# A change to a kernel

A Trainium2 kernel in raw Bass. Each change is traced through the code before it is run; then its result is given, and at the end why.

## The inputs

From the reference program:

~~~python
D_MODEL = 1024
BATCH = 1
SEQ = 256
DEPTH = 2
D_MIX = D_MODEL
GROUP_W = D_MIX // 4
ROPE_THETA = 500000.0
NORM_EPS = 1e-6
Q_BLOCK = 128
NEG = -1e30
FORCE = 1e4
F32 = jnp.float32
MLA_HEADS = 4
MLA_NOPE = 64
MLA_ROPE = 32
MLA_V = GROUP_W // MLA_HEADS
MLA_Q_RANK = 192
MLA_KV_RANK = 128
NSA_HEADS = 4
NSA_HD = GROUP_W // NSA_HEADS
NSA_ROT = NSA_HD // 4
CMP_STRIDE = 16
CMP_LEN = 2 * CMP_STRIDE
SEL_LEN = 64
SEL_TOPN = 16
WINDOW = 512
LRU_W = GROUP_W
LRU_BLOCKS = 4
LRU_BW = LRU_W // LRU_BLOCKS
LRU_C = 8.0
CONV_W = 4
SSD_HEADS = 4
SSD_HD = GROUP_W // SSD_HEADS
SSD_GROUPS = 2
SSD_STATE = 128
SSD_CHUNK = 128
SSD_DI = SSD_HEADS * SSD_HD
SSD_XBC = SSD_DI + 2 * SSD_GROUPS * SSD_STATE
MLA_COLS = MLA_Q_RANK + MLA_KV_RANK + MLA_ROPE
NSA_COLS = NSA_HEADS * NSA_HD + 6 * NSA_HD + 3 * NSA_HEADS
LRU_COLS = 2 * LRU_W
SSD_COLS = SSD_DI + SSD_XBC + SSD_HEADS
IN_COLS = MLA_COLS + NSA_COLS + LRU_COLS + SSD_COLS
D_FF = 3584
N_EXPERTS = 8
TOP_K = 2
~~~

The reference program's inputs, by name, type and shape:

~~~text
x: float32 [1, 256, 1024]
positions: int32 [256]
norm_mix: float32 [2, 1024]
w_in: float32 [2, 1024, 2544]
mla_q_norm: float32 [2, 192]
mla_w_uq: float32 [2, 192, 384]
mla_kv_norm: float32 [2, 128]
mla_w_ukv: float32 [2, 128, 512]
nsa_cmp_pe: float32 [2, 2, 32, 64]
nsa_w_cmp: float32 [2, 2, 2048, 64]
lru_conv_w: float32 [2, 4, 256]
lru_conv_b: float32 [2, 256]
lru_w_gate: float32 [2, 2, 4, 64, 64]
lru_b_gate: float32 [2, 2, 256]
lru_lambda: float32 [2, 256]
ssd_conv_w: float32 [2, 4, 768]
ssd_conv_b: float32 [2, 768]
ssd_dt_bias: float32 [2, 4]
ssd_a_log: float32 [2, 4]
ssd_d: float32 [2, 4]
group_norm: float32 [2, 4, 256]
w_out: float32 [2, 1024, 1024]
norm_ffn: float32 [2, 1024]
ffn_w_gate: float32 [1, 1024, 3584]
ffn_w_up: float32 [1, 1024, 3584]
ffn_w_down: float32 [1, 3584, 1024]
moe_router: float32 [1, 1024, 8]
moe_w_gate: float32 [1, 8, 1024, 3584]
moe_w_up: float32 [1, 8, 1024, 3584]
moe_w_down: float32 [1, 8, 3584, 1024]
norm_final: float32 [1024]
~~~

## The kernel

This version passes the check below. Parts that the changes do not touch are left out, as marked.

~~~python
from contextlib import ExitStack
import numpy as np
import concourse.bass as bass
from concourse import mybir
F32 = mybir.dt.float32
F32R = mybir.dt.float32r
I32 = mybir.dt.int32
U32 = mybir.dt.uint32
ALU = mybir.AluOpType
ACT = mybir.ActivationFunctionType
AX = mybir.AxisListType
P = 128
# ... lines 13 to 23 left out
FC = 512
# ... lines 25 to 27 left out
def trunk(nc, x, positions, norm_mix, w_in, mla_q_norm, mla_w_uq, mla_kv_norm, mla_w_ukv, nsa_cmp_pe,
# ... lines 29 to 32 left out
    S = x.shape[1]
    L = norm_mix.shape[0]
    TB = S // P
    KT = D // P
    FF = ffn_w_gate.shape[2]
    NCH = FF // FC
    FT = FC // P
# ... lines 40 to 52 left out
    MIX_SLOTS, FFN_SLOTS = 14, 6 * NCH
# ... lines 54 to 59 left out
    with ctx:
        def sb(name, shape, dt=F32):
            return ctx.enter_context(nc.sbuf_tensor(name, shape, dt))
        def sem(name):
            return ctx.enter_context(nc.semaphore(name))
# ... lines 65 to 137 left out
        hidT_hi = parts("hidT_hi", 2, FT * P)
        hidT_lo = parts("hidT_lo", 2, FT * P)
# ... lines 140 to 226 left out
        hot = take(2, TB, NE)
        sel = take(TB, NE)
        gatew = take(TB, NE)
        rank1 = take(TB, NE)
        rank = take(TB, JT)
        jgate = take(TB, JT)
        cnt = take(NE)
        ovf = take(NE)
        ovpos = take(NE)
        in_job = take(NE)
        prod8 = take(TB, NE)
        steer_f = take(4)
        topi = sb("topi", [P, TB, 8], U32)
        steer = sb("steer", [1, 4], I32)
        row_from = sb("row_from", [P, 1], U32)
        row_to = sb("row_to", [P, 1], U32)
        normed_rows = nc.dram_tensor("normed_rows", [S, D], F32, kind="Internal").ap()
        sum_rows = nc.dram_tensor("sum_rows", [S + P, D], F32, kind="Internal").ap()
        banks = [ctx.enter_context(nc.psum_tensor(f"bank{i}", [P, 512], F32)) for i in range(8)]
        slot_full = [sem(f"slot_full{i}") for i in range(RING)]
        x_in = [sem(f"x_in{tb}") for tb in range(TB)]
        prow_in, mixw_in, misc_in = sem("prow_in"), sem("mixw_in"), sem("misc_in")
        first_in, first_hi = sem("first_in"), sem("first_hi")
        late_in = sem("late_in")
        pos_in, prow_zero, lru_w_zero = sem("pos_in"), sem("prow_zero"), sem("lru_w_zero")
        consts_ready, inv_ready = sem("consts_ready"), sem("inv_ready")
        pool_chain, dve_chain, act_chain = sem("pool_chain"), sem("dve_chain"), sem("act_chain")
        for_dve, dve_took = sem("for_dve"), sem("dve_took")
        for_act, act_took = sem("for_act"), sem("act_took")
        lam_args, lam_logs, half_b_ready = sem("lam_args"), sem("lam_logs"), sem("half_b_ready")
        rope_args, trig_ready = sem("rope_args"), sem("trig_ready")
        ms_ready, rstd_ready = sem("ms_ready"), sem("rstd_ready")
        hn_ready, proj_done = sem("hn_ready"), sem("proj_done")
        yT_hi_ready, yT_lo_ready = sem("yT_hi_ready"), sem("yT_lo_ready")
# ... lines 261 to 266 stand in the diff
        ym_ready = sem("ym_ready")
        lru_root, lru_diag, lru_rows = sem("lru_root"), sem("lru_diag"), sem("lru_rows")
        o_ready, yn_ready, yT_ready = sem("o_ready"), sem("yn_ready"), sem("yT_ready")
        lru_conv, ssd_conv = sem("lru_conv"), sem("ssd_conv")
        lru_vec, lru_act, ssd_vec, ssd_act = sem("lru_vec"), sem("lru_act"), sem("ssd_vec"), sem("ssd_act")
        hi_ready, lo_ready, units_used = sem("hi_ready"), sem("lo_ready"), sem("units_used")
        hT_hi_ready, ident_ready = sem("hT_hi_ready"), sem("ident_ready")
        mix_in, rdiag_ready = sem("mix_in"), sem("rdiag_ready")
        par_turned, par_taken = sem("par_turned"), sem("par_taken")
        silu_done, hid_ready, hidT_done = sem("silu_done"), sem("hid_ready"), sem("hidT_done")
        hidT_hi_ready, hidT_lo_ready = sem("hidT_hi_ready"), sem("hidT_lo_ready")
        route_logits, route_diff, route_exp = sem("route_logits"), sem("route_diff"), sem("route_exp")
        sel_ready, ranks_done, steer_ready = sem("sel_ready"), sem("ranks_done"), sem("steer_ready")
        pick_ready, slotv_done, from_ready = sem("pick_ready"), sem("slotv_done"), sem("from_ready")
        slotv_took, to_part = sem("slotv_took"), sem("to_part")
        to_ready, hn_stored, sums_stored = sem("to_ready"), sem("hn_stored"), sem("sums_stored")
        xg_in, y_added = sem("xg_in"), sem("y_added")
        sums_in = [sem(f"sums_in{tb}") for tb in range(TB)]
        xg_done, xg_ready = sem("xg_done"), sem("xg_ready")
        xT_hi_ready, xT_lo_ready = sem("xT_hi_ready"), sem("xT_lo_ready")
        y_ready, tok_at_ready, pickT_ready = sem("y_ready"), sem("tok_at_ready"), sem("pickT_ready")
        comb_done, comb_took = sem("comb_done"), sem("comb_took")
        half_added, raw_turned = sem("half_added"), sem("raw_turned")
        raw_act, raw_dve, router_ready = sem("raw_act"), sem("raw_dve"), sem("router_ready")
        pick0_ready, xg0_done, xg0_took = sem("pick0_ready"), sem("xg0_done"), sem("xg0_took")
        x0_hi, x0_lo = sem("x0_hi"), sem("x0_lo")
        hn1_ready = sem("hn1_ready")
        out_ready, out_stored = [sem(f"out_ready{tb}") for tb in range(TB)], sem("out_stored")
        last_hi, last_lo, last_done, last_added = sem("last_hi"), sem("last_lo"), sem("last_done"), sem("last_added")
        PR, n = {}, 0
        for name, rows in (("mix", 8), ("ffn", 8), ("grp", 8), ("lcw", 8), ("lcb", 2), ("lbg", 4), ("lam", 2),
                           ("scw", 24), ("scb", 6), ("kvn", 1), ("qn", 2)):
            PR[name] = n
            n += rows
# ... lines 301 to 314 left out
        for c in range(NCH + 1):
            if c < NCH:
# ... lines 317 to 321 left out
        DENSE = NCH * TB
# ... lines 323 to 327 left out
        def at_down(c, h):
            return AT["down", c] + h
# ... lines 330 to 335 left out
        def _(pe):
            gave = [0, 0]
            def bank(who):
# ... lines 339 to 342 left out
                elif who == 1 and k == 3:
# ... lines 344 to 386 left out
                for l in range(L):
                    pe.transpose(b_par[:, l * P:(l + 1) * P], prow[:, l, :], ident[:, :])
                for l in range(L):
                    for c in range(2):
                        at = 2 * P + (2 * l + c) * (CLEN // 2)
                        mm = pe.transpose(b_par[:, at:at + CLEN // 2], pe_row[:, l, c, :],
                                          ident[0:CLEN // 2, 0:CLEN // 2])
                mm.then_inc(par_turned, 1)
            def products3(o, x_hi, x_lo, w, start, stop, low):
                if low:
                    return pe.matmul(o, x_hi, w, start=False, stop=stop)
                pe.matmul(o, x_hi, w, start=start, stop=False)
                return pe.matmul(o, x_lo, w, start=False, stop=False)
            def parts_of(u0, base, at, low):
                if low:
                    pe.wait_ge(lo_ready, u0 + (at + 1))
                elif isinstance(u0, int) and u0 + at == 0:
                    pe.wait_ge(first_hi, 1)
                else:
                    pe.wait_ge(hi_ready, u0 + (at + 1))
                return (w_lo if low else w_hi)[:, (base + at) % SPLIT, :]
            def ffn(n, base, x_hi, x_lo, u0, s0, more=None, first=False):
                def project(bank0, c, h, at):
                    for low in (False, True):
                        w = parts_of(u0, base, at, low).rearrange("p (k n) -> p k n", k=4)
                        for i in range(n):
                            for k in range(4):
                                t = slice(i * P, (i + 1) * P)
                                if n == TB and bank0 == 0 and c == 0 and i == 0 and k % 2 == 0 and not low:
                                    pe.wait_ge(dve_took, mark["raw", 1] + 2 * h + k // 2 + 1)
                                if first and bank0 == 0 and c == 0 and k % 2 == 0 and not low:
                                    pe.wait_ge(x0_lo, 2 * h + k // 2 + 1)
                                mm = products3(banks[bank0 + (c * n + i) % 2][:, :], x_hi[:, 4 * h + k, t],
                                               x_lo[:, 4 * h + k, t], w[:, k, :], h == 0 and k == 0,
# ... lines 421 to 427 stand in the diff
                        else [(i, low, (0, 1)) for low in (False, True) for i in range(n)]
                    for i, low, halves in order:
                        w = parts_of(u0, base, at_down(c, h), low).rearrange("p (f n) -> p f n", f=2)
                        v = (c * n + i) % 2
                        for half in halves:
                            for f in range(2):
                                t = slice((2 * h + f) * P, (2 * h + f + 1) * P)
                                mm = products3(banks[4 + 2 * i + half][:, :], hidT_hi[:, v, t],
                                               hidT_lo[:, v, t], w[:, f, half * 512:(half + 1) * 512],
                                               c == 0 and h == 0 and f == 0, last and f == 1, low)
                        if n == TB and last and low and (i, halves) != (n - 1, (1,)):
                            mm.then_inc(proj_done, 1)
                        if n == 1 and last and low and halves == (0,):
                            mm.then_inc(half_made, 1)
                    mm.then_inc(units_used, 1)
                def turn_hid(c):
                    for i in range(n):
                        v = (c * n + i) % 2
                        pe.wait_ge(hid_ready, s0 + (c * n + i + 1))
                        for f in range(FT):
                            mm = pe.transpose(banks[2 + v][:, f * P:(f + 1) * P], hid[:, v, f * P:(f + 1) * P],
                                              ident[:, :])
                        mm.then_inc(hidT_done, 1)
                for c in range(NCH):
                    if n == TB and c >= 1:
                        pe.wait_ge(silu_done, s0 + n * c)
                    project(0, c, 0, at_gate(c, 0))
                    if c >= 1:
                        turn_hid(c - 1)
                    project(0, c, 1, at_gate(c, 1))
                    if n == TB and c >= 1:
                        pe.wait_ge(hidT_lo_ready, s0 + n * c)
                    elif n == 1:
                        pe.wait_ge(hidT_lo_ready, s0 + max(c - 1, 0))
                    project(2, c, 0, at_up(c, 0))
                    project(2, c, 1, at_up(c, 1))
                    if more is not None:
# ... lines 465 to 475 stand in the diff
                if l > 0:
                    turn_sums(2 * l)
                p = BASE_MIX[l]
                (qtok, kcat, xb, xbc, qT, kT, nqT, kswT, kcT, ckv, nacs, cvals, cin, xtok, xdt, dec1, kvT2,
                 dec0) = mix_bufs[l]
                def by_token(p, n, first):
                    b = [bank(1), bank(1)]
                    for h in range(2):
                        for low in (False, True):
                            w = parts_of(p, p, h, low).rearrange("p (k n) -> p k n", k=4)
                            opening = p == 0 and h == 0 and not low
                            for ks in ((0, 1), (2, 3)) if opening else (range(4),):
                                if opening and 2 in ks:
                                    pe.wait_ge(hi_ready, 1)
                                for tb in range(TB):
                                    t = slice(tb * P, (tb + 1) * P)
                                    for k in ks:
                                        if first and tb == 0 and k % 2 == 0 and not low:
                                            pe.wait_ge(dve_took, mark["raw", 2 * l] + 2 * h + k // 2 + 1)
                                        mm = products3(b[tb][:, 0:n], hT_hi[:, 4 * h + k, t], hT_lo[:, 4 * h + k, t],
                                                       w[:, k, 0:n], h == 0 and k == 0, h == 1 and k == 3, low)
                                    if h == 1 and low and tb == 0:
                                        give(mm, 1)
                        mm.then_inc(units_used, 1)
                        if p == 0 and h == 0:
                            turn_parameters()
                    filled_by[1].append((units_used, p + 2))
                def by_channel(p, who, z=False, between=None):
                    b = [bank(who) for _ in range(4)]
                    for h in range(2):
                        if h == 1 and between is not None:
                            between()
                        for low in (False, True):
                            w = parts_of(p, p, h, low).rearrange("p (k n) -> p k n", k=4)
                            for i in range(4):
                                for k in range(4):
                                    start, stop = h == 0 and k == 0, h == 1 and k == 3
                                    if z and i >= 2:
                                        t = slice((i - 2) * P, (i - 1) * P)
# ... lines 515 to 524 left out
                        mm.then_inc(units_used, 1)
                    filled_by[who].append((units_used, p + 2))
# ... lines 527 to 575 left out
                for c in range(2):
                    for tb in range(TB):
                        v = utok[:, tb, KV0 + c * HD:KV0 + (c + 1) * HD]
                        t = slice(c * S + tb * P, c * S + (tb + 1) * P)
# ... lines 580 to 765 left out
                def project_output(i):
# ... lines 767 to 775 left out
                    for tb, low, halves in order:
# ... lines 777 to 781 left out
                        for half in halves:
                            for k in range(2):
                                kk, t = 2 * i + k, slice(tb * P, (tb + 1) * P)
# ... lines 785 to 789 left out
                    mm.then_inc(units_used, 1)
# ... lines 791 to 888 left out
            def job(j, u0, s0, spilled=None):
                first = isinstance(j, int) and j == 0
                def more(c):
                    if first and c == 1:
# ... lines 893 to 911 left out
                if not first:
                    pe.wait_ge(xT_lo_ready, j + 1)
                ffn(1, BASE_FFN[1], xT_hi, xT_lo, u0, s0, more, first)
            job(0, BASE_FFN[1], DENSE)
            with pe.Fori(0, NE - 2) as e:
                job(e + 1, e * FFN_SLOTS + (BASE_FFN[1] + FFN_SLOTS), e * NCH + (DENSE + NCH))
            pe.wait_ge(steer_ready, 1)
            novf_r = pe.value_load(steer[0:1, 3:4], min_val=0, max_val=3)
            job(NE - 1, (NE - 1) * FFN_SLOTS + BASE_FFN[1], (NE - 1) * NCH + DENSE)
            with pe.Fori(0, 3) as o:
                pe.matmul(banks[0][:, 0:2 * P], ident[:, :], cbias[:, :], start=True, stop=True)
                with pe.If(novf_r > o):
                    job(o + NE, o * FFN_SLOTS + (BASE_FFN[1] + NE * FFN_SLOTS), o * NCH + (DENSE + NE * NCH), o)
# ... lines 925 to 934 left out
        def _(sp):
# ... lines 936 to 1017 left out
            for half in range(2):
                cols = slice(half * 512, (half + 1) * 512)
# ... lines 1020 to 1144 left out
        def _(act):
# ... lines 1146 to 1166 left out
            act.activation(stat[:, 3:4], ident[:, 0:1], ACT.Copy)
# ... lines 1168 to 1170 left out
            def split(p, dmas=1, n=512):
                fills[p % RING] += 16 * dmas
                act.wait_ge(slot_full[p % RING], fills[p % RING])
                if p >= SPLIT:
                    act.wait_ge(units_used, p - SPLIT + 1)
                dst = w_hi[:, p % SPLIT, :].rearrange("p (k n) -> p k n", k=4)
                act.activation(dst[:, :, 0:n], slot_k(p)[:, :, 0:n], ACT.Copy).then_inc(hi_ready, 1)
            def split_first():
                fills[0] += 16
                act.wait_ge(first_in, 16)
                act.activation(w_hi[:, 0, 0:4 * UA // 2], slot(0)[:, 0:4 * UA // 2], ACT.Copy).then_inc(first_hi, 1)
                act.wait_ge(slot_full[0], fills[0])
                act.activation(w_hi[:, 0, 4 * UA // 2:], slot(0)[:, 4 * UA // 2:], ACT.Copy).then_inc(hi_ready, 1)
            def split_turned(norm, groups=range(4)):
                l, which = divmod(norm, 2)
                c0 = PR["ffn" if which else "mix"]
                for g in groups:
                    n = mark["raw", norm] + g
                    act.wait_ge(*filled_by[0][n])
                    for k in range(2):
                        hi = act.activation(hT_hi[:, 2 * g + k, :], banks[n % 4][:, k * S:(k + 1) * S], ACT.Copy,
                                            scale=par[:, l, c0 + 2 * g + k:c0 + 2 * g + k + 1])
                    hi.then_inc(hT_hi_ready, 1)
            def ffn(n, base, u0, s0, fill0, filled0, ahead, more=None):
                landed = [0] * RING
                def split(at):
                    i = (base + at) % RING
                    landed[i] += 16
                    if at < ahead:
                        return
                    act.wait_ge(slot_full[i], fill0 + (filled0[i] + landed[i]))
                    act.wait_ge(units_used, u0 + (at - SPLIT + 1))
                    act.activation(w_hi[:, (base + at) % SPLIT, :], ring[:, i, :], ACT.Copy).then_inc(hi_ready, 1)
                def turned(c):
                    for i in range(n):
# ... lines 1206 to 1211 stand in the diff
                    if c == 0 and more is not None:
                        more()
                    split(at_up(c, 0))
                    if c >= 1:
                        turned(c - 1)
                    split(at_up(c, 1))
                    act.wait_ge(units_used, u0 + (at_gate(c, 1) + 1))
                    if c == 0 and n == TB:
                        act.wait_ge(rstd_ready, 8)
                    for i in range(n):
                        v = (c * n + i) % 2
                        if n == TB:
                            act.activation(sgate[:, v, :], banks[v][:, :], ACT.Silu, scale=rstd[:, 16 + i:17 + i])\
                                .then_inc(silu_done, 1)
                        else:
                            act.activation(sgate[:, v, :], banks[v][:, :], ACT.Silu).then_inc(silu_done, 1)
                    if c >= 1:
# ... lines 1229 to 1236 stand in the diff
                 dec0) = mix_bufs[l]
                if l == 0:
                    act.wait_ge(dve_took, 1)
                    split_turned(0, (0, 1))
                    split_first()
                    split_turned(0, (2, 3))
                    split(p + 1)
                    for tb in range(TB):
                        mean_square(0, tb, xres[:, tb, :], D, hn[:, tb, :])
                else:
                    split(p)
                    split(p + 1)
                    split_turned(2 * l)
                    for tb in range(TB):
                        act.wait_ge(half_added, 4 + 2 * tb + 2)
                        mean_square(5 * l, tb, xres[:, tb, :], D, hn[:, tb, :])
                split(p + 2, 2, UB + SSD_H)
                if l == 0:
                    act.wait_ge(rope_args, 1)
                    act.activation(trig[:, :, :, :], rr[:, :, :, :], ACT.Sin).then_inc(trig_ready, 1)
                    act.wait_ge(lam_args, 1)
                    act.activation(lru_t[:, :, 1, :], lru_t[:, :, 0, :], ACT.Exp).then_inc(lam_logs, 1)
                    act.wait_ge(lam_logs, 1)
                    act.activation(lru_t[:, :, 3, :], lru_t[:, :, 1, :], ACT.Ln, bias=1.0).then_inc(lam_logs, 1)
                act.wait_ge(rstd_ready, 8 * l + 2)
                for unit, n in ((0, UA), (1, UB + SSD_H)):
                    split(p + 3 + 2 * unit, 1 if unit else 2, 512 if unit else UB + SSD_H)
                    split(p + 4 + 2 * unit)
                    for tb in range(TB):
                        b = filled()
                        act.activation(utok[:, tb, unit * UA:unit * UA + n], b[:, 0:n], ACT.Copy,
                                       scale=rstd[:, 20 * l + tb:20 * l + tb + 1])\
                            .then_inc(act_took, 1)
                b = filled()
                act.activation(rrow[:, :], b[:, 0:S], ACT.Copy).then_inc(act_took, 1)
# ... lines 1272 to 1286 left out
                for i in range(4):
                    b = filled()
                    act.activation(xraw[:, i, 3:3 + S], b[:, 0:S], ACT.Copy).then_inc(act_took, 1)
                for tb in range(TB):
                    b = filled()
                    act.activation(qtok[:, tb, :, :], b[:, 0:MLA_H * QK].rearrange("p (h d) -> p h d", h=MLA_H),
                                   ACT.Copy).then_inc(act_took, 1)
                    v = filled()[:, :].rearrange("p (h d) -> p h d", h=MLA_H)
                    act.activation(kcat[:, tb, :, 0:NOPE], v[:, :, 0:NOPE], ACT.Copy)
                    act.activation(vtok[:, tb, :, 0:HD], v[:, :, NOPE:], ACT.Copy).then_inc(act_took, 1)
                for hp in range(2):
                    b = filled()
                    act.activation(nqT[0:HD, 2 * hp:2 * hp + 2, :],
                                   b[0:HD, :].rearrange("p (h t) -> p h t", h=2), ACT.Copy).then_inc(act_took, 1)
                b = filled()
                act.activation(kvT2[:, :, :], b[:, :].rearrange("p (c t) -> p c t", c=2), ACT.Copy)\
                    .then_inc(act_took, 1)
                b = filled()
                act.activation(kswT[0:HD, :, :], b[0:HD, :].rearrange("p (c t) -> p c t", c=2), ACT.Copy)\
                    .then_inc(act_took, 1)
                for dst in (qT, kT):
                    for hp in range(2):
                        b = filled()
                        act.activation(dst[0:QK, 2 * hp:2 * hp + 2, :],
                                       b[0:QK, :].rearrange("p (h t) -> p h t", h=2), ACT.Copy)\
# ... lines 1312 to 1323 left out
                def turned_probs(n):
# ... lines 1325 to 1327 left out
                    for i in range(1 if br == "cmp" else tb + 1):
                        b = filled()
                        w = P if br == "cmp" else 512
                        act.activation(probT_cmp(n) if br == "cmp" else probT[:, n % 2, i * 512:i * 512 + w], b[:, 0:w],
                                       ACT.Copy)\
                            .then_inc(act_took, 1)
                def turned_output(i, turn):
# ... lines 1335 to 1337 left out
                    for k in range(2):
                        hi = act.activation(yT_hi[:, 2 * i + k, :], banks[at % 4][:, k * S:(k + 1) * S], ACT.Copy,
                                            scale=par[:, l, c0 + k:c0 + k + 1])
                    hi.then_inc(yT_hi_ready, 1)
                for n in range(len(AJ) + 1):
# ... lines 1343 to 1377 left out
                    if n == 6:
                        act.wait_ge(rstd_ready, 8 * l + 4)
                        for tb in range(TB):
                            r0 = 4 * (5 * l + 2) + tb
                            e = act.activation(yn[:, 0, tb, :], oa[:, tb, :], ACT.Copy, scale=rstd[:, r0:r0 + 1])
# ... lines 1383 to 1400 left out
                act.activation(yT_hi[:, 4:6, :], yT[:, 4:6, :], ACT.Copy).then_inc(yT_hi_ready, 1)
# ... lines 1402 to 1407 left out
                if l == 1:
                    for h in range(2):
                        act.wait_ge(raw_turned, h + 1)
                        act.activation(hT[:, 4 * h:4 * h + 4, 0:P],
                                       banks[h][:, :].rearrange("p (k t) -> p k t", k=4), ACT.Copy)\
# ... lines 1413 to 1416 left out
                if l == 1:
                    split(p + 15)
                    act.wait_ge(rstd_ready, 8 * l + 8)
                    act.activation(hn[:, 1, :], xres[:, 1, :], ACT.Copy,
# ... lines 1421 to 1430 left out
            def weighted_output(u0, jobs_before):
                act.wait_ge(units_used, u0)
                act.wait_ge(to_ready, jobs_before + 1)
                for half in range(2):
                    act.activation(ysb[:, half * 512:(half + 1) * 512], banks[4 + half][:, :], ACT.Copy,
                                   scale=slot_w[:, 0:1]).then_inc(y_ready, 1)
            def plain_output(u0):
                act.wait_ge(units_used, u0)
                for half in range(2):
                    act.activation(ysb[:, half * 512:(half + 1) * 512], banks[4 + half][:, :], ACT.Copy)\
                        .then_inc(y_ready, 1)
            def split_tokens(jobs_before, u_read=None):
                act.wait_ge(xg_ready, jobs_before + 1)
                if u_read is not None:
                    act.wait_ge(units_used, u_read)
                act.activation(xT_hi[:, :, :], xg[:, :, :], ACT.Copy).then_inc(xT_hi_ready, 1)
            for q in range(4):
                act.wait_ge(xg0_took, q + 1)
                act.activation(xT_hi[:, 2 * q:2 * q + 2, :], xg[:, 2 * q:2 * q + 2, :], ACT.Copy).then_inc(x0_hi, 1)
            act.wait_ge(x0_hi, 4)
            act.activation(flag2[:, :], ones[:, 0:1], ACT.Copy).then_inc(xT_hi_ready, 1)
            def job(j, u0, s0, spilled=None):
                ahead = 3 if isinstance(j, int) and j == 0 else 0
                def more():
                    if spilled is None:
                        weighted_output(u0, j)
                    else:
                        plain_output(u0)
                ffn(1, BASE_FFN[1], u0, s0, j * PER_JOB, fills, ahead, more)
                split_tokens(j + 1, u0 + (at_up(NCH - 1, 1) + 1))
            job(0, BASE_FFN[1], DENSE)
            with act.Fori(0, NE - 2) as e:
                job(e + 1, e * FFN_SLOTS + (BASE_FFN[1] + FFN_SLOTS), e * NCH + (DENSE + NCH))
            act.wait_ge(steer_ready, 1)
            novf_r = act.value_load(steer[0:1, 3:4], min_val=0, max_val=3)
            job(NE - 1, (NE - 1) * FFN_SLOTS + BASE_FFN[1], (NE - 1) * NCH + DENSE)
            act.wait_ge(y_added, 16 * NE)
            with act.Fori(0, 3) as o:
                with act.If(novf_r > o):
                    job(o + NE, o * FFN_SLOTS + (BASE_FFN[1] + NE * FFN_SLOTS), o * NCH + (DENSE + NE * NCH), o)
# ... lines 1471 to 1473 left out
            for half in range(2):
                if half == 1:
                    act.wait_ge(units_used, novf_r * FFN_SLOTS + (BASE_FFN[1] + NE * FFN_SLOTS))
                act.activation(xT_hi[:, 4 * half:4 * half + 4, :],
                               banks[4 + half][:, :].rearrange("p (k t) -> p k t", k=4), ACT.Copy,
# ... lines 1479 to 1484 left out
        def _(dve):
# ... lines 1486 to 1517 left out
            def rope_start():
# ... lines 1519 to 1527 left out
                for i in range(2):
# ... lines 1529 to 1532 left out
                    for part in PARTS:
                        s_ = src[:, :, :] if src is ang else rr[:, i, :, :]
                        link(dve.scalar_tensor_tensor(out=rr[:, i, :, :], in0=rk[:, i, :, :], scalar=-part, in1=s_,
# ... lines 1536 to 1550 left out
            def split_turned(norm, groups=range(4)):
                l, which = divmod(norm, 2)
                c0 = PR["ffn" if which else "mix"]
                for g in groups:
                    b = filled()
                    dve.wait_ge(hT_hi_ready, 4 * norm + g + 1)
                    for k in range(2):
                        at = 2 * g + k
                        lo = dve.scalar_tensor_tensor(out=hT_lo[:, at, :], in0=b[:, k * S:(k + 1) * S],
                                                      scalar=par[:, l, c0 + at:c0 + at + 1],
                                                      in1=hT_hi[:, at, :].bitcast(F32), op0=ALU.mult, op1=ALU.subtract)
                    take_bank(lo)
            def rope(v, cos, sin, shape):
                n = int(np.prod(shape[1:]))
                names = " ".join("abc"[:len(shape) - 1])
                r = [rt[:, i, 0:n].rearrange(f"p ({names}) -> p {names}", **dict(zip("bc", shape[2:])))
                     if len(shape) > 2 else rt[:, i, 0:n] for i in range(4)]
                after(chain[0])
                for i, (a, t) in enumerate(((v[0], cos), (v[1], sin), (v[1], cos), (v[0], sin))):
                    made = step(dve.tensor_tensor(r[i], a, t, ALU.mult))
                after(made)
                step(dve.tensor_tensor(v[0], r[0], r[1], ALU.subtract))
                return dve.tensor_tensor(v[1], r[2], r[3], ALU.add)
            def split(p, n=512):
                dve.wait_ge(hi_ready, p + 1)
                hi = w_hi[:, p % SPLIT, :].bitcast(F32).rearrange("p (k n) -> p k n", k=4)
                dst = w_lo[:, p % SPLIT, :].rearrange("p (k n) -> p k n", k=4)
                dve.tensor_tensor(dst[:, :, 0:n], slot_k(p)[:, :, 0:n], hi[:, :, 0:n], ALU.subtract)\
                    .then_inc(lo_ready, 1)
            def add_sums(stage, unit):
                for tb in range(TB):
                    for half in range(2):
                        if (tb, half) == (TB - 1, 1):
                            dve.wait_ge(units_used, unit + 1)
                        else:
                            dve.wait_ge(proj_done, 3 * stage + 2 * tb + half + 1)
                        r = xres[:, tb, half * 512:(half + 1) * 512]
                        dve.tensor_tensor(r, r, banks[4 + 2 * tb + half][:, :], ALU.add).then_inc(half_added, 1)
            def ffn(n, base, u0, s0, ahead, more=None):
                def split(at):
                    if at < ahead:
                        return
                    dve.wait_ge(hi_ready, u0 + (at + 1))
                    v = (base + at) % SPLIT
                    dve.tensor_tensor(w_lo[:, v, :], ring[:, (base + at) % RING, :], w_hi[:, v, :].bitcast(F32),
                                      ALU.subtract).then_inc(lo_ready, 1)
                def turned(c):
                    for i in range(n):
                        v = (c * n + i) % 2
# ... lines 1600 to 1605 stand in the diff
                    if c == 0 and n == TB:
                        dve.wait_ge(rstd_ready, 8)
                    for i in range(n):
                        v = (c * n + i) % 2
                        if n == TB:
                            dve.scalar_tensor_tensor(out=hid[:, v, :], in0=banks[2 + v][:, :],
                                                     scalar=rstd[:, 16 + i:17 + i], in1=sgate[:, v, :],
                                                     op0=ALU.mult, op1=ALU.mult).then_inc(hid_ready, 1)
                        else:
                            dve.tensor_tensor(hid[:, v, :], sgate[:, v, :], banks[2 + v][:, :], ALU.mult)\
                                .then_inc(hid_ready, 1)
                for c in range(NCH):
                    split(at_gate(c, 0))
                    split(at_gate(c, 1))
                    if c == 1:
                        hidden(0)
                        if more is not None:
                            more(0)
                    split(at_up(c, 0))
                    if c >= 1:
                        turned(c - 1)
                    split(at_up(c, 1))
                    if c >= 1:
                        split(at_down(c - 1, 0))
                        split(at_down(c - 1, 1))
                        hidden(c)
# ... lines 1632 to 1639 stand in the diff
                 dec0) = mix_bufs[l]
                if l > 0:
                    split_turned(2 * l)
                if l == 0:
                    split_turned(0, (0, 1))
                    split(p)
                    split_turned(0, (2, 3))
                    split(p + 1)
                    b = banks[7]
                    dve.wait_ge(par_turned, 1)
                    rows = b[:, 0:2 * P].rearrange("p (l c) -> p l c", l=L)
                    link(dve.tensor_copy(par[:, :, KT:], rows[:, :, KT:]))
                    link(dve.tensor_copy(par[:, 1, 0:KT], rows[:, 1, 0:KT]))
                    dve.tensor_copy(pe_t[:, :, :, :], b[:, 2 * P:2 * P + L * CLEN]
                                              .rearrange("p (l c j) -> p l c j", l=L, c=2)).then_inc(par_taken, 1)
                    dve.wait_ge(par_taken, 1)
                else:
                    split(p + 1)
                link(dve.memset(lraw[:, 0:2, 0:3], 0.0))
                link(dve.memset(xraw[:, :, 0:3], 0.0))
                if l == 0:
                    lam_start()
                    rope_start()
                split(p + 2, UB + SSD_H)
                dve.wait_ge(rstd_ready, 8 * l + 2)
                for tb in range(TB):
                    ins = dve.tensor_scalar(rdiag[:, tb, :], ident[:, :], rstd[:, 20 * l + tb:20 * l + tb + 1], None,
                                            ALU.mult)
                tell(ins, "rdiag", rdiag_ready)
                if l > 0:
                    dve.wait_ge(late_in, 16 * 2)
                    link(dve.memset(router[:, KT * NE:RW + (KT - 1) * NE], 0.0))
                    gain = par[:, 1, PR["ffn"]:PR["ffn"] + KT].unsqueeze(2).broadcast_to([P, KT, NE])
# ... lines 1673 to 1767 left out
                for half in range(2):
                    r = slice(half * HD, (half + 1) * HD)
# ... lines 1770 to 1799 left out
                def weights_of(n, sums):
                    br, tb = AJ[n]
                    weighed[n] = step(dve.reciprocal(coef[:, n, :], sums))
                    if br != "mla":
                        i = ("cmp", "sel", "win").index(br)
# ... lines 1805 to 1829 left out
                def turned_output(i):
# ... lines 1831 to 1833 left out
                    for k in range(2):
                        lo = dve.scalar_tensor_tensor(out=yT_lo[:, 2 * i + k, :], in0=b[:, k * S:(k + 1) * S],
                                                      scalar=par[:, l, c0 + k:c0 + k + 1],
                                                      in1=yT_hi[:, 2 * i + k, :].bitcast(F32), op0=ALU.mult,
                                                      op1=ALU.subtract)
                    empty_bank(lo)
                g = lraw[:, 2:4, 3:3 + S]
                for n in range(len(AJ) + 2):
# ... lines 1842 to 1970 left out
                    if n == 9:
# ... lines 1972 to 1979 left out
                        dve.tensor_tensor(yT_lo[:, 4:6, :], yT[:, 4:6, :], yT_hi[:, 4:6, :].bitcast(F32), ALU.subtract)\
# ... lines 1981 to 1998 left out
            def rows_to(jobs_before):
# ... lines 2000 to 2005 left out
                dve.tensor_tensor(row_to[:, :], slotv[:, 0:1], spare_part[:, :], ALU.subtract).then_inc(to_ready, 1)
# ... lines 2007 to 2027 left out
            link(dve.tensor_tensor(topw[:, 0, :], top[:, :, 1], top[:, :, 0], ALU.subtract))
# ... lines 2029 to 2082 left out
            def split_tokens(jobs_before):
                dve.wait_ge(xT_hi_ready, jobs_before + 1)
                dve.tensor_tensor(xT_lo[:, :, :], xg[:, :, :], xT_hi[:, :, :].bitcast(F32), ALU.subtract)\
# ... lines 2086 to 2089 left out
            def spill(o):
                link(dve.scalar_tensor_tensor(out=in_job[:, :], in0=ovpos[:, :], scalar=float(o + 1), in1=ovf[:, :],
                                              op0=ALU.is_equal, op1=ALU.mult))
                pickj = in_job[:, :].unsqueeze(1).broadcast_to([P, TB, NE])
                for src, dst in ((rank1, rank), (gatew, jgate)):
                    link(dve.tensor_tensor(prod8[:, :, :], src[:, :, :], pickj, ALU.mult))
                    link(dve.tensor_reduce(dst[:, :, NE + o:NE + o + 1], prod8[:, :, :], AX.X, ALU.add))
                link(dve.tensor_scalar(rank[:, :, NE + o:NE + o + 1], rank[:, :, NE + o:NE + o + 1], -1.0 - P, None,
                                       ALU.add))
                link(dve.tensor_tensor(prod8[:, 0, :], in_job[:, :], iota[:, 0:NE], ALU.mult))
                link(dve.tensor_reduce(steer_f[:, o:o + 1], prod8[:, 0, :], AX.X, ALU.add))
# ... lines 2101 to 2110 left out
            def split0(q):
                dve.wait_ge(x0_hi, q + 1)
                dve.tensor_tensor(xT_lo[:, 2 * q:2 * q + 2, :], xg[:, 2 * q:2 * q + 2, :],
                                  xT_hi[:, 2 * q:2 * q + 2, :].bitcast(F32), ALU.subtract).then_inc(x0_lo, 1)
            gathered0(0)
            for q in range(4):
                if q < 3:
                    gathered0(q + 1)
                if q == 2:
                    dve.tensor_copy(flag[:, 0:1], ones[:, 0:1]).then_inc(xg_ready, 1)
                split0(q)
            dve.wait_ge(x0_lo, 4)
            dve.tensor_copy(flag[:, 0:1], ones[:, 0:1]).then_inc(xT_lo_ready, 1)
            split(BASE_FFN[1] + 1)
            split(BASE_FFN[1] + 2)
            def turned_picks(jobs_before, spilled):
                dve.wait_ge(slotv_took, jobs_before)
                for tb in range(TB):
                    ins = dve.tensor_scalar(tok_at[:, tb:tb + 1], slotv[:, 0:1], float(-tb * P), None, ALU.add)
                ins.then_inc(tok_at_ready, 1)
                dve.wait_ge(tok_at_ready, spilled)
                for tb in range(TB):
                    dve.tensor_scalar(pickT[:, tb, :], iota[:, :], tok_at[:, tb:tb + 1], slotv[:, 1:2],
                                      ALU.is_equal, ALU.mult)
                    dve.tensor_scalar(last_pick[:, tb, :], iota[:, :], tok_at[:, tb:tb + 1], None, ALU.is_equal)
                dve.tensor_copy(last_w[:, :], slotv[:, 1:2]).then_inc(pickT_ready, 1)
            def add_combined(tb, b0, blocks_before):
                dve.wait_ge(comb_done, blocks_before + 1)
                for half in range(2):
                    r = xres[:, tb, half * 512:(half + 1) * 512]
                    ins = dve.tensor_tensor(r, r, banks[b0 + half][:, :], ALU.add)
                ins.then_inc(comb_took, 1)
            def job(j, u0, s0, spilled=None):
                first = isinstance(j, int) and j == 0
                def more(c):
                    if first and c == 0:
                        gates_of_tokens()
# ... lines 2148 to 2156 stand in the diff
                    if c == 2:
                        if rows_in_dram(j, spilled):
                            rows_to(j + 1)
                        elif spilled is None:
                            turned_picks(j + 1, 1)
                        else:
                            turned_picks(j + 1, spilled + 2)
                        picks(j + 1)
                    if c == 3:
                        rows_from(j + 1)
                    if c == 5:
                        gathered(j + 1)
                ffn(1, BASE_FFN[1], u0, s0, 3 if first else 0, more)
                split_tokens(j + 1)
            job(0, BASE_FFN[1], DENSE)
            with dve.Fori(0, NE - 2) as e:
                job(e + 1, e * FFN_SLOTS + (BASE_FFN[1] + FFN_SLOTS), e * NCH + (DENSE + NCH))
            dve.wait_ge(steer_ready, 1)
            novf_r = dve.value_load(steer[0:1, 3:4], min_val=0, max_val=3)
            job(NE - 1, (NE - 1) * FFN_SLOTS + BASE_FFN[1], (NE - 1) * NCH + DENSE)
            for tb in range(TB):
                dve.wait_ge(sums_in[tb], 16)
            with dve.Fori(0, 3) as o:
                with dve.If(novf_r > o):
                    job(o + NE, o * FFN_SLOTS + (BASE_FFN[1] + NE * FFN_SLOTS), o * NCH + (DENSE + NE * NCH), o)
            for half in range(2):
                part = slice(4 * half, 4 * half + 4)
                dve.wait_ge(last_hi, half + 1)
                dve.scalar_tensor_tensor(out=xT_lo[:, part, :],
                                         in0=banks[4 + half][:, :].rearrange("p (k t) -> p k t", k=4),
                                         scalar=last_w[:, 0:1], in1=xT_hi[:, part, :].bitcast(F32), op0=ALU.mult,
                                         op1=ALU.subtract).then_inc(last_lo, 1)
            cols = [slice(0, 512), slice(512, 1024)]
# ... lines 2190 to 2229 left out
~~~

## The check

Each version is built for the chip and then run in the instruction-level simulator with its race detector on. The run must end, and the outputs must be finite and agree with the reference within bounds. A version can fail by a data race, a semaphore race, a deadlock, NaN or inf, wrong values, a read of memory that it has not written, or a refusal by the build. The simulator fills memory that was never written with NaN and refuses most reads of bytes that still belong to an earlier tile. The race detector takes semaphore waits and drains, with what follows from them, as order. Queue order serves between TensorE's matmuls and transposes, except in the row-tile case below; on another engine it does not order a compute instruction's write after an earlier compute instruction's read, whatever the distance. It also counts as data races, when nothing orders them, two engines on one PSUM bank and 32-partition quadrant, reads included; two matmuls from different row tiles of one tiling mode into one bank and quadrant; and two Pool instructions in which different Q7 cores both read or both write the same 16 partitions, the cores being counted from each operand's start partition. A wait on an engine's compute instruction covers its earlier compute instructions. Most reads of SBUF or PSUM bytes last written under another tensor's name are refused, padding included.

## Change 1, to the kernel above

~~~diff
--- before.py
+++ after.py
@@ -261,6 +261,8 @@
         spread_ready = sem("spread_ready")
         sum_cols = sem("sum_cols")
         half_made, last_sums = sem("half_made"), sem("last_sums")
+        left_hi = sem("left_hi")
+        left_lo = sem("left_lo")
         cn_ready = sem("cn_ready")
         qk_roped, nsa_roped, cin_ready, gate_th = sem("qk_roped"), sem("nsa_roped"), sem("cin_ready"), sem("gate_th")
         exp_ready, masked = sem("exp_ready"), sem("masked")
@@ -421,7 +423,9 @@
                                                h == 1 and k == 3, low)
                     mm.then_inc(units_used, 1)
                 def down(c, h):
-                    if h == 0:
+                    if n == TB and c == NCH - 1 and h == 0:
+                        pe.wait_ge(left_lo, TB)
+                    elif h == 0 or (n == TB and c == NCH - 1):
                         pe.wait_ge(hidT_lo_ready, s0 + n * (c + 1))
                     last = c == NCH - 1 and h == 1
                     order = [(i, low, (half,)) for i in range(n) for half in range(2) for low in (False, True)] if last \
@@ -465,11 +469,9 @@
                         more(c)
                     if c >= 1:
                         down(c - 1, 0)
-                        if c == NCH - 1 and n == 1:
+                        if c == NCH - 1:
                             turn_hid(c)
                         down(c - 1, 1)
-                if n > 1:
-                    turn_hid(NCH - 1)
                 down(NCH - 1, 0)
                 down(NCH - 1, 1)
             for l in range(L):
@@ -1206,6 +1208,14 @@
                         v = (c * n + i) % 2
                         act.wait_ge(hidT_done, s0 + (c * n + i + 1))
                         act.activation(hidT_hi[:, v, :], banks[2 + v][:, :], ACT.Copy).then_inc(hidT_hi_ready, 1)
+                def turned_half(h):
+                    part = slice(2 * h * P, 2 * (h + 1) * P)
+                    act.wait_ge(units_used, u0 + (at_down(NCH - 2, h) + 1))
+                    for v in range(TB):
+                        act.wait_ge(hidT_done, s0 + ((NCH - 1) * TB + v + 1))
+                        act.activation(hidT_hi[:, ((NCH - 1) * TB + v) % 2, part],
+                                       banks[2 + ((NCH - 1) * TB + v) % 2][:, part], ACT.Copy)\
+                            .then_inc(hidT_hi_ready if h else left_hi, 1)
                 for c in range(NCH):
                     split(at_gate(c, 0))
                     split(at_gate(c, 1))
@@ -1229,8 +1239,13 @@
                         split(at_down(c - 1, 0))
                         split(at_down(c - 1, 1))
                 split(at_down(NCH - 1, 0))
-                turned(NCH - 1)
+                if n == TB:
+                    turned_half(0)
+                else:
+                    turned(NCH - 1)
                 split(at_down(NCH - 1, 1))
+                if n == TB:
+                    turned_half(1)
             for l in range(L):
                 p = BASE_MIX[l]
                 (qtok, kcat, xb, xbc, qT, kT, nqT, kswT, kcT, ckv, nacs, cvals, cin, xtok, xdt, dec1, kvT2,
@@ -1600,6 +1615,16 @@
                         dve.wait_ge(hidT_hi_ready, s0 + (c * n + i + 1))
                         dve.tensor_tensor(hidT_lo[:, v, :], banks[2 + v][:, :], hidT_hi[:, v, :].bitcast(F32),
                                           ALU.subtract).then_inc(hidT_lo_ready, 1)
+                def turned_half(h):
+                    part = slice(2 * h * P, 2 * (h + 1) * P)
+                    for v in range(TB):
+                        if h == 0:
+                            dve.wait_ge(left_hi, v + 1)
+                        else:
+                            dve.wait_ge(hidT_hi_ready, s0 + ((NCH - 1) * TB + v + 1))
+                        i = ((NCH - 1) * TB + v) % 2
+                        dve.tensor_tensor(hidT_lo[:, i, part], banks[2 + i][:, part], hidT_hi[:, i, part].bitcast(F32),
+                                          ALU.subtract).then_inc(hidT_lo_ready if h else left_lo, 1)
                 def hidden(c):
                     dve.wait_ge(units_used, u0 + (at_up(c, 1) + 1))
                     dve.wait_ge(silu_done, s0 + n * (c + 1))
@@ -1632,8 +1657,13 @@
                         if more is not None:
                             more(c)
                 split(at_down(NCH - 1, 0))
-                turned(NCH - 1)
+                if n == TB:
+                    turned_half(0)
+                else:
+                    turned(NCH - 1)
                 split(at_down(NCH - 1, 1))
+                if n == TB:
+                    turned_half(1)
             for l in range(L):
                 p = BASE_MIX[l]
                 (qtok, kcat, xb, xbc, qT, kT, nqT, kswT, kcT, ckv, nacs, cvals, cin, xtok, xdt, dec1, kvT2,
@@ -2148,9 +2178,9 @@
                     if first and c == 1:
                         rows_from(0)
                         crowded()
-                    if first and c in (3, 4, 6):
-                        spill((3, 4, 6).index(c))
-                    if first and c == 6:
+                    if first and c in (1, 3, 4):
+                        spill((1, 3, 4).index(c))
+                    if first and c == 4:
                         steered()
                     if c < TB and spilled is not None:
                         add_combined(c, 6, spilled * 2 + c)
~~~

### Trace

1. The hunks, in order.
- Semaphores: `left_hi` and `left_lo` are added.
- PE `down`: for n == TB and the last chunk, h == 0 waits `left_lo` >= TB, and h == 1 now waits `hidT_lo_ready`.
- PE loop: `turn_hid(NCH - 1)` moves between `down(c - 1, 0)` and `down(c - 1, 1)` for the dense case too. It touches hid and banks 2 and 3.
- ACT: a new `turned_half(h)` reads half of bank 2+v, writes half of `hidT_hi`, and increments `left_hi` or `hidT_hi_ready`.
- ACT tail: for n == TB, half 0 comes before `split(at_down(NCH - 1, 1))` and half 1 after it.
- DVE: the matching `turned_half` reads the same bank halves and writes `hidT_lo`; its tail is arranged the same way.
- DVE `job`: the spills move from c = 3, 4, 6 to 1, 3, 4, and `steered()` moves from c = 6 to 4.

2. Numbers. D_FF = 3584 and FC = 512 give NCH = 7; TB = 2; FT = 4. For n = 2, `v = (c * n + i) % 2` equals i, so token block 0 uses bank 2 and block 1 uses bank 3. The AT table is mostly left out. The order of the splits and 6 * NCH = 42 units suggest gate/up of chunk 6 at 34 to 37, down(5) at 38 and 39, and down(6) at 40 and 41. DENSE = 14 follows the dense part, so s0 is taken as 0 here.

3. Does the earlier `turn_hid(6)` deadlock? PE is past down(5,0), so `units_used` reaches u0+39. It waits `hid_ready` 13 and 14, which DVE gives in `hidden(6)` after `split(at_down(5, 1))`. That split needs ACT's hi part of unit 39, whose wait is `u0 + (at - SPLIT + 1)` = u0+40-SPLIT. Any SPLIT of at least 1 is satisfied by u0+39. `hidden(6)` also needs `silu_done` 14, which ACT gives before unit 38. The chain proceeds.

4. May `turn_hid(6)` overwrite banks 2 and 3? Their last readers are DVE's `hidden(6)`, one instruction per bank, each incrementing `hid_ready`. `pe.wait_ge(hid_ready, s0 + (c * n + i + 1))` covers bank 2 at 13 and bank 3 at 14. down(5,1) writes banks 4 to 7 meanwhile, so there is no clash.

5. Does half 0 overwrite `hidT_hi` still wanted by down(5,1)? `down` reads columns `(2 * h + f) * P`: h = 0 uses 0:256 and h = 1 uses 256:512. ACT half 0 writes 0:256 after `units_used` u0+39, which the last matmul of down(5,0) raises. Half 1 writes 256:512 after u0+40, raised by down(5,1). DVE's `hidT_lo` writes inherit these through `left_hi` and `hidT_hi_ready`. The part slices separate the live halves.

6. Do the counts agree? Chunks 0 to 5 give 12 on `hidT_hi_ready` and `hidT_lo_ready`. Half 1 adds two to each, reaching 14, which is what down(6,1) waits for as `s0 + n * (c + 1)` and where DENSE starts the jobs. `left_hi` goes to 1 and 2; `left_lo` reaches 2 and PE waits 2. The absolute values need a single dense call; the layer loop holding it is left out.

7. Do ACT and DVE meet on a PSUM bank? The two halves of one token block lie in one 2 KiB bank: bytes 0:1024 and 1024:2048 of bank 2. In the old `turned`, ACT read the whole bank once and DVE read it after `hidT_hi_ready`, so ACT never came back to it. Now the sequence is:
- ACT half 0: reads bank 2 [0:256], `left_hi` = 1; reads bank 3 [0:256], `left_hi` = 2.
- DVE half 0: after `left_hi` 1 reads bank 2 [0:256], then after 2 reads bank 3 [0:256], raising `left_lo`.
- ACT: `split(at_down(6, 1))`, then half 1 reads bank 2 [256:512] and bank 3 [256:512].

The question is which wait orders ACT's half 1 after DVE's half 0 on the same bank.

8. ACT's waits after its half 0 are these. In half 1, `units_used` >= u0+40 is met by down(5,1). That unit needs DVE's lo part of unit 39, made before `hidden(6)` and so before DVE's half 0. `hidT_done` 13 and 14 come from `turn_hid(6)`, also earlier. Neither `left_lo` nor `hidT_lo_ready` is waited on by ACT.

9. Could the split of unit 41 supply the order? Its `units_used` wait is u0+42-SPLIT. Only SPLIT = 1 would reach u0+41, meaning down(6,0) and hence `left_lo` 2. The SPLIT constant is not printed, but a `% SPLIT` index and job 0's three units split ahead point to several slots. With two or more, the wait is at most u0+40. The `slot_full` wait depends on an SP transfer whose lines are left out; freeing a ring slot for unit 41 needs a unit at least RING earlier, and DVE splits units up to 40 before its half 0. No ordering route shows there.

10. So DVE's read of bank 2 [0:256] and ACT's read of bank 2 [256:512] are unordered, and bank 3 has the same pair. All 128 partitions are involved, hence every quadrant. The Trainium skill's PSUM page says ScalarE-read with VectorE-read on one bank × quadrant raises `PSUM_COLLISION`, disjoint columns included, and that the colliding readers mostly get wrong data. The check counts reads as well. DVE's bank 3 read starts after `left_hi` 2 and its own bank 2 work, while ACT has one split and the waits of step 8 before half 1.

11. The remaining places. New operands: fp32 PSUM reads into SBUF by ACT and DVE, one PSUM input per DVE instruction, all starting at partition 0, so they are legal. Every half of `hidT_hi` and `hidT_lo` that down(6) reads is written before it. Banks 2 and 3 are next reused behind PE's `hidT_lo_ready` 14, after the last DVE read.

12. Spills: `spill(0)` at c = 1 still follows `crowded()`, whose body is unseen. It writes the rank column NE + o, and `link` chains its instructions. `steered()` still follows `spill(2)`, at c = 4. An earlier `steer_ready` only loosens its waiters. Nothing printed breaks here.

13. Weighing: counts, half buffers and progress hold. The fault met first is the pair of ACT and DVE reads on banks 2 and 3 in the dense last chunk. It lacks an order on every schedule, so the race detector should report it. The forecast is a data race by PSUM bank conflict, with residual doubt only about unseen SPLIT and SP lines.

Verdict before the run: it fails with a data race (chance of passing: 8 in 100).

### Result

The version failed with a data race.

~~~text
PsumBankConflict: PSUM bank conflict (core 0): Activation READ(bank2) and the earlier DVE READ(bank2) both use PSUM bank 2, partitions 0-31, and nothing orders them: the earlier instruction is DVE instruction #372 and engine Activation is only synchronized with DVE instructions through #370.
Prior Instruction I-9602 : DVE TensorTensor wait:S[left_hi]>=1 out=[dt.float32r@hidT_lo_52_set:[[1024, 128], [1, 256]]] in=[dt.float32@bank2_set:[[512, 128], [1, 256]], dt.float32@hidT_hi_51_set:[[1024, 128], [1, 256]]] op=AluOpType.subtract  update:S[left_lo]++1
Current Instruction I-7740 : ACT Activation wait:S[hidT_done]>=13 out=[dt.float32r@hidT_hi_51_set+256:[[1024, 128], [1, 256]]] in=[dt.float32@bank2_set+256:[[512, 128], [1, 256]], 0, 1, 0] func=ActivationFunctionType.Copy  update:S[hidT_hi_ready]++1
~~~

## Why change 1 failed

Another version passed the same check. Against the failing version:

~~~diff
--- before.py
+++ after.py
@@ -1213,6 +1213,8 @@
                     act.wait_ge(units_used, u0 + (at_down(NCH - 2, h) + 1))
                     for v in range(TB):
                         act.wait_ge(hidT_done, s0 + ((NCH - 1) * TB + v + 1))
+                        if h == 1:
+                            act.wait_ge(left_lo, v + 1)
                         act.activation(hidT_hi[:, ((NCH - 1) * TB + v) % 2, part],
                                        banks[2 + ((NCH - 1) * TB + v) % 2][:, part], ACT.Copy)\
                             .then_inc(hidT_hi_ready if h else left_hi, 1)
~~~

In the dense last chunk, change 1 cuts each evacuation of banks 2 and 3 into two column halves. ACT reads `banks[2 + ((NCH - 1) * TB + v) % 2][:, part]` twice, and DVE's `turned_half(0)` reads the same bank between those reads. DVE waits for ACT through `left_hi`, but ACT's half 1 waits only `units_used` and `hidT_done`, and neither covers DVE's half-0 subtraction.

The message shows that pair on bank 2: DVE I-9602, waiting `left_hi`>=1, reads columns 0:256; ACT I-7740, waiting `hidT_done`>=13, reads from column 256. ACT is synchronized with DVE through #370, and the read is #372. The columns are disjoint, but the rule, printed in the check and in the Trainium skill's PSUM page, goes by bank and 32-partition quadrant, reads included.

The repair's `act.wait_ge(left_lo, v + 1)` under `if h == 1` holds ACT's half-1 read of each bank until DVE's half-0 read of that bank has completed. That is a real order, so it cures the fault.

In the passing kernel `turned` had ACT read each bank once a chunk, whole, before DVE, so ACT did not return to it within the chunk.

A chip would be harmed if the reads overlap: that page measures ScalarE-read with VectorE-read as `PSUM_COLLISION`, with readers mostly getting wrong data. This kernel on a chip: not run.

The trace in hindsight. Step 10 decided it, on the search for an ordering wait in steps 7 to 9: the same two column ranges of bank 2 and the same missing wait as in the message. Recounted: 12 increments before half 1 and 14 after, `left_hi` and `left_lo` each reaching 2, `hidT_done` 13 for bank 2 as printed in I-7740.

Step 9 leaned on the unprinted SPLIT, RING and SP lines; the message settles that doubt, since ACT was known to be past DVE only through #370. Step 2 took the AT order and s0 = 0 as a guess, and the printed wait of 13 agrees with s0 = 0. The bank 3 pair is likely, not named by the message; the repair's `v + 1` covers it too.

To carry over. When one PSUM bank's evacuation by two engines is cut into column halves and the other engine is released after the first half, check that the engine coming back for the second half waits on the other engine's read of the first; disjoint columns do not separate them, and reads count.
